# A change to a kernel

A Trainium2 kernel in raw Bass. Each change is traced through the code before it is run; then its result is given, and at the end why.

## The inputs

From the reference program:

~~~python
D_MODEL = 1024
BATCH = 1
SEQ = 1024
DEPTH = 1
DSWA_PATTERNS = ((128, 1), (512, 4), (2048, 16))
DSWA_GROUPS = 3
DSWA_HEADS = 4
DSWA_HEAD_DIM = 64
DSWA_BLOCK = 128
CONV_CH = 256
CONV_WIDTH = 31
GLA_HEADS = 4
GLA_DK = 64
GLA_DV = 128
GLA_GATE_RANK = 16
GLA_TAU = 16.0
GLA_CHUNK = 64
SB_HEADS = 4
SB_HEAD_DIM = 64
SB_BLOCK = 128
N_BRANCH = 4
D_FF = 4 * D_MODEL
NORM_EPS = 1e-6
A_QK = DSWA_GROUPS * DSWA_HEADS * DSWA_HEAD_DIM
A_OUT = DSWA_HEADS * DSWA_HEAD_DIM
C_QK = GLA_HEADS * GLA_DK
C_V = GLA_HEADS * GLA_DV
D_W = SB_HEADS * SB_HEAD_DIM
IN_SPLITS = (A_QK, A_QK, A_QK, 2 * CONV_CH, C_QK, C_QK, C_V, C_V, GLA_GATE_RANK, D_W, D_W, D_W, N_BRANCH * D_MODEL)
IN_WIDTH = sum(IN_SPLITS)
kernel_name = "hybrid_gated_parallel_mixer_block"
_drawn_inputs = setup_inputs
def setup_inputs(seed: int = 0) -> dict:
    key = jax.random.key(seed)
    ks = jax.random.split(key, 26)
    L, D = DEPTH, D_MODEL
    def nrm(k, shape, scale):
        return jax.random.normal(k, shape, jnp.float32) * scale
    def gain(k, shape):
        return 1.0 + nrm(k, shape, 0.05)
    return {
        "x": nrm(ks[0], (BATCH, SEQ, D), 1.0),
        "c": nrm(ks[1], (BATCH, D), 1.0),
        "w_ada": nrm(ks[2], (L, D, 6 * D), 0.5 * D ** -0.5),
        "b_ada": nrm(ks[3], (L, 6 * D), 0.02),
        "g_mix": gain(ks[4], (L, D)),
        "w_in": nrm(ks[5], (L, D, IN_WIDTH), D ** -0.5),
        "q_gain": gain(ks[6], (L, DSWA_HEAD_DIM)),
        "k_gain": gain(ks[7], (L, DSWA_HEAD_DIM)),
        "conv_w": nrm(ks[8], (L, CONV_WIDTH, CONV_CH), CONV_WIDTH ** -0.5),
        "conv_b": nrm(ks[9], (L, CONV_CH), 0.02),
        "conv_ln_g": gain(ks[10], (L, CONV_CH)),
        "conv_ln_b": nrm(ks[11], (L, CONV_CH), 0.02),
        "gla_w_gate": nrm(ks[12], (L, GLA_GATE_RANK, C_QK), GLA_GATE_RANK ** -0.5),
        "gla_b_gate": nrm(ks[13], (L, C_QK), 0.1),
        "gla_o_gain": gain(ks[14], (L, GLA_DV)),
        "w_br_a": nrm(ks[15], (L, A_OUT, D), A_OUT ** -0.5),
        "w_br_b": nrm(ks[16], (L, CONV_CH, D), CONV_CH ** -0.5),
        "w_br_c": nrm(ks[17], (L, C_V, D), C_V ** -0.5),
        "w_br_d": nrm(ks[18], (L, D_W, D), D_W ** -0.5),
        "w_out": nrm(ks[19], (L, D, D), D ** -0.5),
        "g_mlp": gain(ks[20], (L, D)),
        "w_up": nrm(ks[21], (L, D, D_FF), D ** -0.5),
        "w_down": nrm(ks[22], (L, D_FF, D), D_FF ** -0.5),
    }
def setup_inputs(seed=0):
    import zlib
    import numpy as np
    out = dict(_drawn_inputs(seed))
    spreads = {}
    factors = {'q_gain': 8.0,
     'k_gain': 8.0,
     'conv_b': 8.0,
     'conv_ln_g': 5.552,
     'conv_ln_b': 27.231,
     'gla_b_gate': 4.487,
     'gla_o_gain': 5.514}
    for name, (base, spread) in spreads.items():
        noise = np.random.default_rng([zlib.crc32(name.encode()), seed]).standard_normal(out[name].shape)
        drawn = base * np.exp(spread * noise) if base else spread * noise
        out[name] = __import__('jax').numpy.asarray(drawn.astype(out[name].dtype))
    for name, factor in factors.items():
        out[name] = (out[name] * factor).astype(out[name].dtype)
    return out
~~~

## The kernel

This version passes the check below. Parts that the changes do not touch are left out, as marked.

~~~python
from contextlib import ExitStack
import concourse.bass as bass
from concourse import mybir
F32 = mybir.dt.float32
F32R = mybir.dt.float32r
U8 = mybir.dt.uint8
I32 = mybir.dt.int32
ACT = mybir.ActivationFunctionType
ALU = mybir.AluOpType
AX = mybir.AxisListType
P = 128
D = 1024
S = 1024
KT = D // P
HALF = 512
NH = S // HALF
# ... lines 17 to 27 left out
Y_FIRST = [Y_A, Y_B, Y_C, Y_D, Y_TILES]
V_BADA, V_GMIX, V_GMLP, V_CB, V_LNG, V_LNB, V_BG, V_OG, V_QG, V_KG, V_C = 0, 48, 56, 64, 66, 68, 70, 72, 73, 74, 75
V_ROWS = V_C + KT
N_MOD = 48
M_SH1, M_SC1, M_GT1, M_SH2, M_SC2, M_GT2 = 0, 8, 16, 24, 32, 40
class Kernel:
    in_use = []
def sems(nc, ctx, *names):
    Kernel.in_use += [nc.alloc_semaphore(n) for n in names]
    return Kernel.in_use[-len(names):]
def recycle_semaphores(nc):
    nc.clear_and_free_semaphores(Kernel.in_use)
    Kernel.in_use = []
    nc.all_engine_barrier()
def feature_tiles(ap):
# ... lines 43 to 49 stand in the diff
        convw_rows = ctx.enter_context(nc.sbuf_tensor("convw_rows", [31, 2 * P], F32))
        ada = ctx.enter_context(nc.sbuf_tensor("ada", [P, 2, KT, HALF], F32))
        ada_sum = ctx.enter_context(nc.sbuf_tensor("ada_sum", [P, 4, HALF], F32))
        ps_t = ctx.enter_context(nc.psum_tensor("ps_t", [P, 4, HALF], F32))
        ps_v = ctx.enter_context(nc.psum_tensor("ps_v", [P, HALF], F32))
        ps_m = ctx.enter_context(nc.psum_tensor("ps_m", [P, HALF], F32))
        vec_zeroed, vec_in = sems(nc, ctx, "vec_zeroed", "vec_in")
        x_in = sems(nc, ctx, "x_in0", "x_in1")
# ... lines 58 to 64 stand in the diff
        vec = [
            (V_C, c[0].rearrange("(r p) -> r p", p=P)),
            (V_BADA, b_ada[0].rearrange("(r p) -> r p", p=P)), (V_GMIX, g_mix[0].rearrange("(r p) -> r p", p=P)),
            (V_GMLP, g_mlp[0].rearrange("(r p) -> r p", p=P)), (V_CB, conv_b[0].rearrange("(r p) -> r p", p=P)),
            (V_LNG, ln_g[0].rearrange("(r p) -> r p", p=P)), (V_LNB, ln_b[0].rearrange("(r p) -> r p", p=P)),
            (V_BG, b_gate[0].rearrange("(r p) -> r p", p=P)), (V_OG, o_gain),
# ... lines 71 to 74 left out
        def _(sp):
# ... lines 76 to 87 left out
            sp.dma_start(feature_tiles(k.xT_dram), xT[:, :, :]).then_inc(xt_out, 16)
            sp.wait_ge(xt_out, 16)
        @block.gpsimd
        def _(pool):
            nc.gpsimd.memset(k.ident[:, :], 0.0)
            nc.gpsimd.memset(k.ones[:, :], 1.0)
            nc.gpsimd.memset(k.eps[:, :], EPS)
            nc.gpsimd.memset(k.reach[:, :], 1.0).then_inc(const_step, 1)
            pool.wait_ge(const_step, 1)
            nc.gpsimd.affine_select(out=k.ident[:, :], in_=k.ident[:, :], compare_op=ALU.not_equal, fill=1.0,
# ... lines 98 to 104 stand in the diff
            for row, src in vec:
                act.dma_start(vec_rows[row:row + src.shape[0], :], src).then_inc(vec_in, 16)
            for row, src in ((V_QG, q_gain), (V_KG, k_gain)):
                for h in range(2):
                    act.dma_start(vec_rows[row:row + 1, 64 * h:64 * h + 64], src).then_inc(vec_in, 16)
            act.dma_start(convw_rows[:, :], conv_w[0]).then_inc(vec_in, 16)
            for g in range(2 * KT):
                act.wait_ge(turned, g + 1)
                tt, q = g // 2, g % 2
# ... lines 114 to 120 stand in the diff
            for a in range(2):
                for b in range(2):
                    nc.vector.memset(k.headsum[64 * a:64 * a + 64, 64 * b:64 * b + 64], 1.0 if a == b else 0.0)
            dve.wait_ge(vec_turned, 1)
            nc.vector.tensor_copy(k.cols[:, :], ps_v[:, 0:P]).then_inc(vec_taken, 1)
# ... lines 126 to 128 left out
            for n in range(N_ADA):
                dve.wait_ge(ada_in[n % 2], 16 * (n // 2 + 1))
                for kt in range(KT):
# ... lines 132 to 134 left out
                    else:
                        dve.wait_ge(ada_step, KT * n + kt)
                        ins = nc.vector.scalar_tensor_tensor(out=ada_sum[:, n], in0=ada[:, n % 2, kt], scalar=ck, in1=ada_sum[:, n],
                                                             op0=ALU.mult, op1=ALU.add)
                    ins.then_inc(ada_step, 1)
            dve.wait_ge(ada_done, 1)
# ... lines 141 to 149 stand in the diff
            pe.wait_ge(vec_in, 16 * n_vec)
            nc.tensor.transpose(ps_v[:, 0:P], vec_rows[:, :], k.ident[:, :]).then_inc(vec_turned, 1)
# ... lines 152 to 155 left out
            for g in range(2 * KT):
# ... lines 157 to 159 left out
                    pe.wait_ge(taken, g - 3)
                for a in range(4):
# ... lines 162 to 203 stand in the diff
                nc.vector.tensor_tensor(xn[:, t % 2], xT[:, t, :], rinv[:, :], ALU.mult).then_inc(scaled, 1)
                dve.wait_ge(scaled, t + 1)
                if t >= 2:
                    dve.wait_ge(lo_ready, t - 1)
                nc.vector.tensor_scalar(hf[:, t % 2], xn[:, t % 2], scale[:, t:t + 1], shift[:, t:t + 1], ALU.mult, ALU.add).then_inc(full_ready, 1)
        def gpsimd(self, pool):
            for t in range(KT):
# ... lines 211 to 220 stand in the diff
    with ExitStack() as ctx:
        raw = ctx.enter_context(nc.sbuf_tensor("pj_raw", [P, 2, KT, P], F32))
        w_hi = ctx.enter_context(nc.sbuf_tensor("pj_w_hi", [P, 2, KT, P], F32R))
        w_lo = ctx.enter_context(nc.sbuf_tensor("pj_w_lo", [P, 2, KT, P], F32R))
# ... lines 225 to 227 left out
        ps_m = ctx.enter_context(nc.psum_tensor("pj_ps_m", [P, HALF], F32))
        ada_in, ada_step, ada_done, mod_ready = sems(nc, ctx, "pj_ada_in", "pj_ada_step", "pj_ada_done", "pj_mod_ready")
        ada_view = w_ada[0].rearrange("(t p) n -> p t n", p=P)
        ps = ctx.enter_context(nc.psum_tensor("pj_ps", [P, 2, NH, HALF], F32))
        raw_in = [sems(nc, ctx, f"pj_raw_in{s}")[0] for s in range(2)]
        stored = [sems(nc, ctx, f"pj_stored{s}")[0] for s in range(2)]
        a_g = ctx.enter_context(nc.sbuf_tensor("cv_in", [P, 2 * C, S], F32))
        padded = ctx.enter_context(nc.sbuf_tensor("cv_padded", [P, C, PAD + S], F32))
        acc = ctx.enter_context(nc.sbuf_tensor("cv_acc", [P, C, S], F32))
        centred = ctx.enter_context(nc.sbuf_tensor("cv_centred", [P, C, S], F32))
        sq = ctx.enter_context(nc.sbuf_tensor("cv_sq", [P, C, S], F32))
        rinv = ctx.enter_context(nc.sbuf_tensor("cv_rinv", [P, S], F32))
        ps_stat = ctx.enter_context(nc.psum_tensor("cv_ps_stat", [P, NH, HALF], F32))
# ... lines 241 to 246 stand in the diff
        lo_ready = sems(nc, ctx, "pj_lo_ready")[0]
        multiplied = sems(nc, ctx, "pj_multiplied")[0]
        copied = sems(nc, ctx, "pj_copied")[0]
        block = ctx.enter_context(nc.Block())
        w_view = w_in[0].rearrange("(t p) n -> p t n", p=P)
        proj = k.proj
        def pairs(eng, body, after_loop=None, before_last=None):
            body(0, 0, P, first=True, mod=True)
# ... lines 255 to 265 left out
        def _(sp):
            def store(i, s, width):
                sp.wait_ge(copied, i * 4 + 2 * s + 2)
                sp.dma_start(proj[bass.ds(i * (2 * P) + s * P, width), :], out[0:width, s]).then_inc(stored[s], 16)
            def body(i, skip, width, first=False, mod=False):
                if mod:
                    ada_column = sp.snap(i * (ADA_CHUNK * P) + ADA_FIRST * P)
                for s in range(2 if width == P else 1):
                    if mod and s == 0 and not first:
                        sp.wait_ge(ada_step, i * KT)
                    if not first:
                        sp.wait_ge(lo_ready, i * 2 + s - 1)
                    src = COL_LOW if skip is None else i * (2 * P) + (s * P + skip)
                    sp.dma_start(raw[:, s, :, 0:width], w_view[:, :, bass.ds(src, width)]).then_inc(raw_in[s], 16)
# ... lines 280 to 292 left out
            sp.dma_start(feature_tiles(k.mix[Y_B * P:Y_C * P, :]), acc[:, :, :]).then_inc(cv_stored, 16)
# ... lines 294 to 297 left out
        def _(act):
            def split(i, s, width, first=False):
                act.wait_ge(raw_in[s], i * 16 + 16)
                if not first:
                    act.wait_ge(multiplied, i * 4 + 2 * s - 2)
                nc.scalar.activation(w_hi[:, s, :, 0:width], raw[:, s, :, 0:width], ACT.Copy).then_inc(hi_ready, 1)
            def copy(i, s, width, first=False):
                if not first:
                    act.wait_ge(stored[s], i * 16)
                for h in range(NH):
                    act.wait_ge(multiplied, i * 4 + 2 * s + h + 1)
                    nc.scalar.activation(out[0:width, s, h * HALF:(h + 1) * HALF], ps[0:width, s, h, :], ACT.Copy).then_inc(copied, 1)
            def body(i, first=False):
                for s in range(2):
                    copy(i - 1, s, P, first)
# ... lines 313 to 318 stand in the diff
            act.wait_ge(cv_loaded, 16)
            nc.scalar.activation(gate, gate, ACT.Sigmoid).then_inc(gated, 1)
# ... lines 321 to 326 left out
            nc.scalar.activation(sq[:, :, :].rearrange(flat), centred[:, :, :].rearrange(flat), ACT.Square).then_inc(squared, 1)
            copy(20, 0, RANK)
            act.wait_ge(var_done, 1)
            nc.scalar.activation(rinv[:, :], ps_stat[:, :, :].rearrange("p h c -> p (h c)"), ACT.Ln, scale=1.0 / CONV_CH,
                                 bias=k.eps[:, 0:1]).then_inc(rooted, 1)
            act.wait_ge(rooted, 1)
            nc.scalar.activation(rinv[:, :], rinv[:, :], ACT.Exp, scale=-0.5).then_inc(rooted, 1)
            for c in range(C):
                act.wait_ge(scaled, c + 1)
                nc.scalar.activation(sq[:, c, :], centred[:, c, :], ACT.Sigmoid).then_inc(swished, 1)
        @block.gpsimd
        def _(pool):
            def body(i, skip, width, first=False, mod=False):
                for s in range(2 if width == P else 1):
# ... lines 341 to 357 stand in the diff
                        pe.wait_ge(mod_ready, i)
                    for m in range(ADA_CHUNK):
                        last = nc.tensor.matmul(ps_m[:, m:m + 1], ada_sum[:, m * P:(m + 1) * P], k.ones[:, 0:1], start=True, stop=True)
                    last.then_inc(ada_done, 1)
            def statistic(values, done):
                for c in range(C):
                    for h in range(NH):
                        last = nc.tensor.matmul(ps_stat[:, h, :], k.ones[:, :], values[:, c, h * HALF:(h + 1) * HALF], start=(c == 0), stop=(c == C - 1))
# ... lines 366 to 370 left out
            pe.wait_ge(squared, 1)
            statistic(sq, var_done)
        @block.vector
        def _(dve):
            def modulation(i, first=False):
# ... lines 376 to 378 left out
                for kt in range(KT):
                    ck = k.cols[:, V_C + kt:V_C + kt + 1]
                    if kt == 0:
                        ins = nc.vector.tensor_scalar(ada_sum[:, :], ada[:, kt], ck, None, ALU.mult)
                    else:
                        dve.wait_ge(ada_step, i * KT + kt)
                        ins = nc.vector.scalar_tensor_tensor(out=ada_sum[:, :], in0=ada[:, kt], scalar=ck, in1=ada_sum[:, :],
                                                             op0=ALU.mult, op1=ALU.add)
                    ins.then_inc(ada_step, 1)
# ... lines 388 to 393 stand in the diff
            nc.vector.memset(padded[:, :, 0:PAD], 0.0).then_inc(padding, 1)
            dve.wait_ge(gated, 1)
            nc.vector.tensor_tensor(padded[:, :, PAD:PAD + S], a_g[:, 0:C, :], a_g[:, C:2 * C, :], ALU.mult).then_inc(padding, 1)
            dve.wait_ge(padding, 2)
            for j in range(CONV_WIDTH):
                for c in range(C):
                    if j == 0:
                        ins = nc.vector.tensor_scalar(acc[:, c, :], padded[:, c, 0:S], k.taps[:, c, 0:1],
# ... lines 402 to 408 left out
            for c in range(C):
                nc.vector.scalar_tensor_tensor(out=centred[:, c, :], in0=ps_stat[:, :, :].rearrange("p h c -> p (h c)"), scalar=-1.0 / CONV_CH,
                                               in1=acc[:, c, :], op0=ALU.mult, op1=ALU.add).then_inc(centred_ready, 1)
            dve.wait_ge(rooted, 2)
            for c in range(C):
                dve.wait_ge(centred_ready, c + 1)
                nc.vector.tensor_tensor(acc[:, c, :], centred[:, c, :], rinv[:, :], ALU.mult).then_inc(normed, 1)
            dve.wait_ge(squared, 1)
            for c in range(C):
                dve.wait_ge(normed, c + 1)
                nc.vector.tensor_scalar(centred[:, c, :], acc[:, c, :], k.cols[:, V_LNG + c:V_LNG + c + 1],
                                        k.cols[:, V_LNB + c:V_LNB + c + 1], ALU.mult, ALU.add).then_inc(scaled, 1)
            for c in range(C):
                dve.wait_ge(swished, c + 1)
                nc.vector.tensor_tensor(acc[:, c, :], centred[:, c, :], sq[:, c, :], ALU.mult).then_inc(cv_out, 1)
def split_product(nc, out, w_hi, w_lo, x_hi, x_lo, first=True, last=True):
    tiles = w_hi.shape[1]
    for t in range(tiles):
        begin, end = first and t == 0, last and t == tiles - 1
        nc.tensor.matmul(out, w_hi[:, t, :], x_hi[:, t, :], start=begin, stop=False)
        nc.tensor.matmul(out, w_hi[:, t, :], x_lo[:, t, :], start=False, stop=False)
        mm = nc.tensor.matmul(out, w_lo[:, t, :], x_hi[:, t, :], start=False, stop=end)
    return mm
def stage_merge(nc, k, w_in, w_br):
    Y_EARLY = Y_TILES - 4
    N_TILES = D // P
    with ExitStack() as ctx:
# ... lines 436 to 556 left out
        def _(pe):
            def body(n, first=False):
                for i in range(4):
# ... lines 560 to 570 left out
                    t0, t1 = Y_FIRST[i], Y_FIRST[i + 1]
# ... lines 572 to 609 left out
def stage_out(nc, k, w_out, m_hi, m_lo, xT, rinv):
    N_TILES = D // P
    with ExitStack() as ctx:
        raw = ctx.enter_context(nc.sbuf_tensor("wo_raw", [P, 2, KT, P], F32))
        w_hi = ctx.enter_context(nc.sbuf_tensor("wo_hi", [P, 2, KT, P], F32R))
        w_lo = ctx.enter_context(nc.sbuf_tensor("wo_lo", [P, 2, KT, P], F32R))
        m_raw = ctx.enter_context(nc.sbuf_tensor("wo_m_raw", [P, KT, S], F32))
        sq = ctx.enter_context(nc.sbuf_tensor("wo_sq", [P, 2, S], F32))
        ps = ctx.enter_context(nc.psum_tensor("wo_ps", [P, 2, NH, HALF], F32))
        ps_sq = ctx.enter_context(nc.psum_tensor("wo_ps_sq", [P, NH, HALF], F32))
# ... lines 620 to 622 left out
        hi_ready, lo_ready, m_hi_ready, m_lo_ready, multiplied, summed, squared, sq_summed, logged = sems(
# ... lines 624 to 645 left out
        def _(act):
# ... lines 647 to 651 left out
            def square(n):
# ... lines 653 to 677 left out
        def _(pe):
            def product(n, h, t0, t1):
                return split_product(nc, ps[:, n % 2, h, :], w_hi[:, n % 2, t0:t1, :], w_lo[:, n % 2, t0:t1, :],
                                     m_hi[:, t0:t1, h * HALF:(h + 1) * HALF], m_lo[:, t0:t1, h * HALF:(h + 1) * HALF],
                                     first=(t0 == 0), last=(t1 == KT))
# ... lines 683 to 696 left out
            for n in range(2, N_TILES):
                pe.wait_ge(lo_ready, n + 1)
                pe.wait_ge(summed, n - 1)
                for h in range(NH):
                    last = product(n, h, 0, KT)
                last.then_inc(multiplied, 1)
# ... lines 703 to 706 left out
        def _(dve):
            nc.vector.scalar_tensor_tensor(out=k.scale2[:, :], in0=k.mod[:, M_SC2:M_SC2 + KT], scalar=1.0,
                                           in1=k.cols[:, V_GMLP:V_GMLP + KT], op0=ALU.add, op1=ALU.mult)
            for t in range(KT):
                dve.wait_ge(m_hi_ready, t + 1)
                nc.vector.tensor_tensor(m_lo[:, t, :], m_raw[:, t], m_hi[:, t, :].bitcast(F32), ALU.subtract).then_inc(m_lo_ready, 1)
            for n in range(N_TILES):
                dve.wait_ge(x_in[n], 16)
                dve.wait_ge(multiplied, n + 1)
                nc.vector.scalar_tensor_tensor(out=xT[:, n, :], in0=ps[:, n % 2, :, :].rearrange("p h c -> p (h c)"),
                                               scalar=k.mod[:, M_GT1 + n:M_GT1 + n + 1], in1=xT[:, n, :],
                                               op0=ALU.mult, op1=ALU.add).then_inc(summed, 1)
def stage_mlp(nc, k, w_up, w_down, h_hi, h_lo, xT, rinv, scale, shift, out):
    BF = 4
    NB = D_FF // (BF * P)
    with ExitStack() as ctx:
        raw = ctx.enter_context(nc.sbuf_tensor("ff_raw", [P, 2, KT * P], F32))
        w_hi = ctx.enter_context(nc.sbuf_tensor("ff_hi", [P, 2, KT * P], F32R))
        w_lo = ctx.enter_context(nc.sbuf_tensor("ff_lo", [P, 2, KT * P], F32R))
        u_hi = ctx.enter_context(nc.sbuf_tensor("u_hi", [P, 2, BF, S], F32R))
        u_lo = ctx.enter_context(nc.sbuf_tensor("u_lo", [P, 2, BF, S], F32R))
        relu = ctx.enter_context(nc.sbuf_tensor("ff_relu", [P, 2, S], F32))
        square = ctx.enter_context(nc.sbuf_tensor("ff_square", [P, 2, S], F32))
        ps_u = ctx.enter_context(nc.psum_tensor("ff_ps_u", [P, 2, NH, HALF], F32))
        ps_d = ctx.enter_context(nc.psum_tensor("ff_ps_d", [P, 2, NH, HALF], F32))
        raw_in = sems(nc, ctx, "ff_in0", "ff_in1")
# ... lines 733 to 739 stand in the diff
        up_view = w_up[0].rearrange("(t p) n -> p t n", p=P)
        down_view = w_down[0].rearrange("(b t p) n -> p (b t) n", p=P, t=BF)
        def slot(t, s, width):
            return t[:, s, :].rearrange("p (t n) -> p t n", n=width)
# ... lines 744 to 753 left out
        def _(sp):
            def step(b, up, down, parity=None):
# ... lines 756 to 759 left out
                for f in range(n_up + (BF if down else 0)):
                    column = sp.snap(b * (BF * P) + (BF * P + f * P)) if f < n_up else None
                    if not (up and not down and f < 2):
                        sp.wait_ge(lo_ready, w0 + (f - 1))
# ... lines 764 to 771 left out
            for t in range(KT):
                sp.wait_ge(rows_ready[0], t + 1)
                sp.wait_ge(rows_ready[1], t + 1)
                sp.dma_start(out[0, t * P:(t + 1) * P, :], relu[:, t % 2]).then_inc(out_stored[t % 2], 16)
# ... lines 776 to 778 left out
        def _(act):
# ... lines 780 to 808 left out
            def hidden(b, f, free, slot_u, recycled):
# ... lines 810 to 812 left out
                nc.scalar.activation(relu[:, f % 2], ps_u[:, f % 2, :, :].rearrange("p h c -> p (h c)"), ACT.Relu).then_inc(relu_ready, 1)
# ... lines 814 to 816 left out
                nc.scalar.activation(u_hi[:, slot_u, f, :], relu[:, f % 2], ACT.Square).then_inc(u_hi_ready, 1)
            def step(b, up, down, parity=None):
                peeled = parity is None
# ... lines 820 to 829 stand in the diff
                        split_up(b, f + 2, "first" if not down else "later")
                    elif down:
# ... lines 832 to 849 left out
            for t in range(KT):
# ... lines 851 to 853 left out
                nc.scalar.activation(relu[:, t % 2, 0:HALF], ps_u[:, t % 2, 0, :], ACT.Copy).then_inc(rows_ready[0], 1)
        @block.gpsimd
        def _(pool):
            def low(s, count):
                pool.wait_ge(hi_ready, count)
                nc.gpsimd.tensor_tensor(w_lo[:, s], raw[:, s], w_hi[:, s].bitcast(F32), ALU.subtract).then_inc(lo_ready, 1)
            def step(b, up, down, parity=None):
                w0 = 0 if up and not down else b * 8 + 4
# ... lines 862 to 871 stand in the diff
                    if f < n_up:
                        pool.wait_ge(square_ready, b * 4 + (4 + f + 1))
                        pool.wait_ge(u_hi_ready, b * 4 + (4 + f + 1))
                        su = 1 - par(b, parity)
                        nc.gpsimd.tensor_tensor(u_lo[:, su, f, :], square[:, f % 2], u_hi[:, su, f, :].bitcast(F32),
                                                ALU.subtract).then_inc(u_lo_ready, 1)
# ... lines 878 to 881 left out
        def _(pe):
            def step(b, up, down, parity=None):
                w0 = 0 if up and not down else b * 8 + 4
# ... lines 885 to 891 stand in the diff
                        for h in range(NH):
                            last = split_product(nc, ps_u[:, f, h, :], slot(w_hi, f, P)[:, t:t + 1, :], slot(w_lo, f, P)[:, t:t + 1, :],
                                                 h_hi[:, t:t + 1, h * HALF:(h + 1) * HALF], h_lo[:, t:t + 1, h * HALF:(h + 1) * HALF],
# ... lines 895 to 897 left out
                for f in range(2 if opening else 0, n_up):
                    pe.wait_ge(lo_ready, w0 + (f + 1))
# ... lines 900 to 908 left out
                for q in range(BF):
                    pe.wait_ge(lo_ready, w0 + (n_up + q + 1))
                    hi, lo = slot(w_hi, q % 2, 2 * P), slot(w_lo, q % 2, 2 * P)
                    for m in range(2):
                        if not (parity is None and b == 0 and q == 0):
                            pe.wait_ge(summed, b * 8 + (2 * q + m - 1))
# ... lines 915 to 919 left out
            pe.wait_ge(summed, 8 * NB)
# ... lines 921 to 929 left out
        def _(dve):
            def step(b, up, down, parity=None):
                for f in range(BF if up else 0):
# ... lines 933 to 935 left out
                    nc.vector.tensor_tensor(square[:, f % 2], relu[:, f % 2], relu[:, f % 2], ALU.mult).then_inc(square_ready, 1)
                for n in range(KT if down else 0):
                    dve.wait_ge(down_done, b * 8 + (n + 1))
                    if not (parity is None and b == 0):
                        dve.wait_ge(summed, b * 8 + (n - 7))
# ... lines 941 to 954 stand in the diff
                if t >= 2:
                    dve.wait_ge(out_stored[t % 2], 16 * (t // 2))
                nc.vector.tensor_copy(relu[:, t % 2, HALF:D], ps_d[:, t % 2, 0, :]).then_inc(rows_ready[1], 1)
UNIT_STEP = (1, 4, 8)
A_HEADS = 4
E = 64
# ... lines 961 to 979 left out
def stage_window(nc, k):
    UNITS = [(g, u) for g in range(3) for u in range(8)]
    slopes = [2.0 ** (-8.0 * (i + 1) / 12) for i in range(12)]
    with ExitStack() as outer:
        qk = outer.enter_context(nc.sbuf_tensor("wa_qk", [P, 2 * A_TILES, S], F32))
        v_tok = outer.enter_context(nc.sbuf_tensor("wa_v_tok", [P, len(UNITS), A_HEADS * E], F32))
        bias = outer.enter_context(nc.sbuf_tensor("wa_bias", [P, 12, 2 * P], F32))
        with ExitStack() as ctx:
            vT = ctx.enter_context(nc.sbuf_tensor("wa_vT", [P, A_TILES, S], F32))
            sq = ctx.enter_context(nc.sbuf_tensor("wa_sq", [P, 2, S], F32))
            rinv = ctx.enter_context(nc.sbuf_tensor("wa_rinv", [P, 2, S], F32))
# ... lines 991 to 996 left out
            q_in, k_in, v_in, squared, summed, logged, rooted, normed, turned, v_copied, rel_ready, bias_scaled, bias_cut = sems(
# ... lines 998 to 1005 left out
            def _(act):
                nc.scalar.preload_act_table_set("natural_log_exp_and_others")
                def square(t):
# ... lines 1009 to 1013 left out
                for t in range(2 * A_TILES):
# ... lines 1015 to 1019 left out
                    nc.scalar.activation(rinv[:, t % 2], ps_n[:, t % 2, :, :].rearrange("p h c -> p (h c)"), ACT.Ln,
                                         scale=1.0 / E, bias=k.eps[:, 0:1]).then_inc(logged, 1)
# ... lines 1022 to 1077 left out
        with ExitStack() as ctx:
# ... lines 1079 to 1081 left out
            negmax = ctx.enter_context(nc.sbuf_tensor("wa_negmax", [P, 2, A_HEADS], F32))
# ... lines 1083 to 1156 left out
            def _(act):
                for n in range(N + 1):
                    if n < N:
                        act.wait_ge(negmax_ready, n + 1)
                        for h in range(A_HEADS):
                            nc.scalar.activation(prob[:, n % 2, head_slot(h), span(n)], prob[:, n % 2, head_slot(h), span(n)], ACT.Exp,
                                                 bias=negmax[:, n % 2, h:h + 1], scale=E ** -0.5,
                                                 accum_out=row[:, n % 4, A_HEADS * E + A_HEADS + h:A_HEADS * E + A_HEADS + h + 1]).then_inc(exped, 1)
                    if n >= 1:
# ... lines 1166 to 1169 left out
                        cols = A_HEADS * key_tiles(*UNITS[m])
# ... lines 1171 to 1181 left out
    with ExitStack() as ctx:
# ... lines 1183 to 1190 left out
        ps = ctx.enter_context(nc.psum_tensor("wm_ps", [P, 4, HALF], F32))
        part_in, step, exped, turned, copied, stored = sems(nc, ctx, "wm_part_in", "wm_step", "wm_exped", "wm_turned", "wm_copied", "wm_stored")
# ... lines 1193 to 1252 left out
def stage_gla(nc, k, w_gate):
    with ExitStack() as outer:
        def hold(name, shape, dt=F32):
            return outer.enter_context(nc.sbuf_tensor(name, shape, dt))
# ... lines 1257 to 1263 left out
        with ExitStack() as ctx:
# ... lines 1265 to 1271 left out
            ps = ctx.enter_context(nc.psum_tensor("gl_ps", [P, 2, NH, HALF], F32))
            ps_t = ctx.enter_context(nc.psum_tensor("gl_ps_t", [P, 4, HALF], F32))
            low_in, qk_in, v_in, pre_done, act_step, dve_step, carry_ready, turned, copied = sems(
# ... lines 1275 to 1308 left out
            def _(act):
# ... lines 1310 to 1315 left out
                for c in range(2):
                    last = nc.scalar.activation(pre[:, c, :], ps[:, c, :, :].rearrange("p h c -> p (h c)"), ACT.Identity,
                                                bias=k.cols[:, V_BG + c:V_BG + c + 1])
# ... lines 1319 to 1355 left out
        with ExitStack() as ctx:
            parts = ctx.enter_context(nc.sbuf_tensor("gl_parts", [P, 2, 2 * S], F32))
# ... lines 1358 to 1363 left out
            ps = ctx.enter_context(nc.psum_tensor("gl_ps_att", [P, 4, 2, HALF], F32))
# ... lines 1365 to 1449 left out
        with ExitStack() as late:
# ... lines 1451 to 1510 left out
            with ExitStack() as ctx:
                sq = ctx.enter_context(nc.sbuf_tensor("gn_sq", [P, 2, S], F32))
                rinv = ctx.enter_context(nc.sbuf_tensor("gn_rinv", [P, 2, S], F32))
                sig = ctx.enter_context(nc.sbuf_tensor("gn_sig", [P, 2, S], F32))
                ps = ctx.enter_context(nc.psum_tensor("gn_ps", [P, 2, NH, HALF], F32))
                squared, summed, act_step, used, stored = sems(nc, ctx, "gn_squared", "gn_summed", "gn_act_step", "gn_used", "gn_stored")
# ... lines 1517 to 1562 left out
def stage_stick(nc, k):
    with ExitStack() as outer:
        qk = outer.enter_context(nc.sbuf_tensor("sb_qk", [P, 4, S], F32))
        v_tok = outer.enter_context(nc.sbuf_tensor("sb_v_tok", [P, S // P, SB_HEADS * E], F32))
        with ExitStack() as ctx:
            vT = ctx.enter_context(nc.sbuf_tensor("sb_vT", [P, 2, S], F32))
            ps = ctx.enter_context(nc.psum_tensor("sb_ps_v", [P, 4, HALF], F32))
            loaded, q_loaded, turned, copied, scaled = sems(nc, ctx, "sb_loaded", "sb_q_loaded", "sb_turned", "sb_copied", "sb_scaled")
# ... lines 1571 to 1589 left out
        with ExitStack() as ctx:
# ... lines 1591 to 1606 left out
            def cols(n):
# ... lines 1608 to 1764 left out
def build(nc, a, out):
# ... lines 1766 to 1772 left out
    with ExitStack() as ctx:
# ... lines 1774 to 1776 left out
        k.ones = sb("ones", [P, P])
        k.headsum = sb("headsum", [P, P])
        k.reach = sb("reach", [P, P])
        k.cols = sb("cols", [P, P])
        k.taps = sb("taps", [P, 2, 31])
        k.mod = sb("mod", [P, N_MOD])
        k.scale1 = sb("scale1", [P, KT])
        k.scale2 = sb("scale2", [P, KT])
        k.eps = sb("eps", [P, 1])
# ... lines 1786 to 1795 stand in the diff
                stage_merge(nc, k, a["w_in"], [a["w_br_a"], a["w_br_b"], a["w_br_c"], a["w_br_d"]])
        x1T = sb("x1T", [P, KT, S])
# ... lines 1798 to 1800 left out
        with nc.sbuf_tensor("h2_hi", [P, KT, S], F32R) as h2_hi, nc.sbuf_tensor("h2_lo", [P, KT, S], F32R) as h2_lo:
            stage_mlp(nc, k, a["w_up"], a["w_down"], h2_hi, h2_lo, x1T, rinv2, k.scale2, k.mod[:, M_SH2:M_SH2 + KT], out)
# ... lines 1803 to 1817 left out
~~~

## The check

Each version is built for the chip and then run in the instruction-level simulator with its race detector on. The run must end, and the outputs must be finite and agree with the reference within bounds. A version can fail by a data race, a semaphore race, a deadlock, NaN or inf, wrong values, a read of memory that it has not written, or a refusal by the build. The simulator fills memory that was never written with NaN and refuses most reads of bytes that still belong to an earlier tile. The race detector takes semaphore waits and drains, with what follows from them, as order. Queue order serves between TensorE's matmuls and transposes, except in the row-tile case below; on another engine it does not order a compute instruction's write after an earlier compute instruction's read, whatever the distance. It also counts as data races, when nothing orders them, two engines on one PSUM bank and 32-partition quadrant, reads included; two matmuls from different row tiles of one tiling mode into one bank and quadrant; and two Pool instructions in which different Q7 cores both read or both write the same 16 partitions, the cores being counted from each operand's start partition. A wait on an engine's compute instruction covers its earlier compute instructions. Most reads of SBUF or PSUM bytes last written under another tensor's name are refused, padding included.

## Change 1, to the kernel above

~~~diff
--- before.py
+++ after.py
@@ -43,7 +43,7 @@
     return ap.rearrange("(t p) c -> p t c", p=P)
 ADA_FIRST = 2 * KT
 ADA_CHUNK = 2
-def stage_prepare(nc, k, x, c, w_ada, b_ada, g_mix, g_mlp, conv_w, conv_b, ln_g, ln_b, b_gate, o_gain, q_gain, k_gain, xT):
+def stage_prepare(nc, k, x, c, w_ada, b_ada, g_mix, g_mlp, conv_w, conv_b, ln_g, ln_b, b_gate, o_gain, q_gain, k_gain, xT, rinv):
     with ExitStack() as ctx:
         x_rows = ctx.enter_context(nc.sbuf_tensor("x_rows", [P, 2, D], F32))
         vec_rows = ctx.enter_context(nc.sbuf_tensor("vec_rows", [P, P], F32))
@@ -58,7 +58,9 @@
         ada_in = sems(nc, ctx, "ada_in0", "ada_in1")
         const_step, const_ready, turned, taken, vec_turned, vec_taken, ada_step, ada_done, mod_done, xt_out = sems(
             nc, ctx, "const_step", "const_ready", "turned", "taken", "vec_turned", "vec_taken", "ada_step", "ada_done", "mod_done", "xt_out")
-        norm = norm_parts(nc, k, ctx, "n1", xT, k.scale1, k.mod[:, M_SH1:M_SH1 + KT], k.h_hi, k.h_lo)
+        sq = ctx.enter_context(nc.sbuf_tensor("n1_sq", [P, 2, S], F32))
+        ps_sq = ctx.enter_context(nc.psum_tensor("n1_ps_sq", [P, NH, HALF], F32))
+        squared, sq_summed, logged = sems(nc, ctx, "n1_squared", "n1_sq_summed", "n1_logged")
         block = ctx.enter_context(nc.Block())
         x_view = x[0].rearrange("(t p) d -> p t d", p=P)
         ada_view = w_ada[0].rearrange("(t p) n -> p t n", p=P)
@@ -98,7 +100,6 @@
                                     base=0, pattern=[[-1, P]], channel_multiplier=1).then_inc(const_ready, 1)
             nc.gpsimd.affine_select(out=k.reach[:, :], in_=k.reach[:, :], compare_op=ALU.is_ge, fill=0.0,
                                     base=0, pattern=[[-1, P]], channel_multiplier=1).then_inc(const_ready, 1)
-            norm.gpsimd(pool)
         @block.scalar
         def _(act):
             act.wait_ge(vec_zeroed, 1)
@@ -114,7 +115,15 @@
                 nc.scalar.activation(xT[:, 4 * q:4 * q + 4, tt * P:(tt + 1) * P],
                                      ps_t[:, g % 4, :].rearrange("p (a b) -> p a b", a=4), ACT.Copy).then_inc(taken, 1)
             act.wait_ge(taken, 2 * KT)
-            norm.scalar(act, lambda t: None)
+            nc.scalar.preload_act_table_set("natural_log_exp_and_others")
+            for t in range(KT):
+                if t >= 2:
+                    act.wait_ge(sq_summed, t - 1)
+                nc.scalar.activation(sq[:, t % 2], xT[:, t, :], ACT.Square).then_inc(squared, 1)
+            act.wait_ge(sq_summed, KT)
+            nc.scalar.activation(rinv[:, :], ps_sq[:, :, :].rearrange("p h c -> p (h c)"), ACT.Ln, scale=1.0 / D, bias=k.eps[:, 0:1]).then_inc(logged, 1)
+            act.wait_ge(logged, 1)
+            nc.scalar.activation(rinv[:, :], rinv[:, :], ACT.Exp, scale=-0.5)
         @block.vector
         def _(dve):
             nc.vector.memset(vec_rows[:, :], 0.0).then_inc(vec_zeroed, 1)
@@ -141,9 +150,7 @@
             nc.vector.tensor_tensor(k.mod[:, 0:ADA_FIRST], ps_m[:, 0:ADA_FIRST], k.cols[:, V_BADA:V_BADA + ADA_FIRST], ALU.add).then_inc(mod_done, 1)
             dve.wait_ge(mod_done, 1)
             nc.vector.scalar_tensor_tensor(out=k.scale1[:, :], in0=k.mod[:, M_SC1:M_SC1 + KT], scalar=1.0,
-                                           in1=k.cols[:, V_GMIX:V_GMIX + KT], op0=ALU.add, op1=ALU.mult).then_inc(mod_done, 1)
-            dve.wait_ge(mod_done, 2)
-            norm.vector(dve)
+                                           in1=k.cols[:, V_GMIX:V_GMIX + KT], op0=ALU.add, op1=ALU.mult)
         @block.tensor
         def _(pe):
             pe.wait_ge(const_ready, 2)
@@ -162,42 +169,23 @@
                     last = nc.tensor.transpose(ps_t[:, g % 4, a * P:(a + 1) * P],
                                                x_rows[:, g // 2 % 2, (4 * (g % 2) + a) * P:(4 * (g % 2) + a + 1) * P], k.ident[:, :])
                 last.then_inc(turned, 1)
-            norm.tensor(pe)
+            for t in range(KT):
+                pe.wait_ge(squared, t + 1)
+                for h in range(NH):
+                    last = nc.tensor.matmul(ps_sq[:, h, :], k.ones[:, :], sq[:, t % 2, h * HALF:(h + 1) * HALF], start=(t == 0), stop=(t == KT - 1))
+                last.then_inc(sq_summed, 1)
             pe.wait_ge(ada_step, KT * N_ADA)
             for m in range(ADA_FIRST):
                 last = nc.tensor.matmul(ps_m[:, m:m + 1], ada_sum[:, m // 4, (m % 4) * P:(m % 4 + 1) * P], k.ones[:, 0:1], start=True, stop=True)
             last.then_inc(ada_done, 1)
-def norm_parts(nc, k, ctx, name, xT, scale, shift, h_hi, h_lo):
-    sq = ctx.enter_context(nc.sbuf_tensor(f"{name}_sq", [P, 2, S], F32))
-    rinv = ctx.enter_context(nc.sbuf_tensor(f"{name}_rinv", [P, S], F32))
-    xn = ctx.enter_context(nc.sbuf_tensor(f"{name}_xn", [P, 2, S], F32))
-    hf = ctx.enter_context(nc.sbuf_tensor(f"{name}_hf", [P, 2, S], F32))
-    ps = ctx.enter_context(nc.psum_tensor(f"{name}_ps", [P, NH, HALF], F32))
-    squared, summed, logged, rooted, scaled, hi_ready, full_ready, lo_ready = sems(
-        nc, ctx, *(f"{name}_{s}" for s in ("squared", "summed", "logged", "rooted", "scaled", "hi_ready", "full_ready", "lo_ready")))
+def apply_norm(nc, ctx, name, xT, rinv, scale, shift, h_hi, h_lo, xn, hf):
+    scaled, hi_ready, full_ready, lo_ready = sems(nc, ctx, *(f"{name}_{s}" for s in ("scaled", "hi_ready", "full_ready", "lo_ready")))
     class Parts:
-        def scalar(self, act, tile_there):
-            nc.scalar.preload_act_table_set("natural_log_exp_and_others")
-            for t in range(KT):
-                tile_there(t)
-                if t >= 2:
-                    act.wait_ge(summed, t - 1)
-                nc.scalar.activation(sq[:, t % 2], xT[:, t, :], ACT.Square).then_inc(squared, 1)
-            act.wait_ge(summed, KT)
-            nc.scalar.activation(rinv[:, :], ps[:, :, :].rearrange("p h c -> p (h c)"), ACT.Ln, scale=1.0 / D, bias=k.eps[:, 0:1]).then_inc(logged, 1)
-            act.wait_ge(logged, 1)
-            nc.scalar.activation(rinv[:, :], rinv[:, :], ACT.Exp, scale=-0.5).then_inc(rooted, 1)
+        def scalar(self, act):
             for t in range(KT):
                 act.wait_ge(scaled, t + 1)
                 nc.scalar.activation(h_hi[:, t, :], xn[:, t % 2], ACT.Identity, scale=scale[:, t:t + 1], bias=shift[:, t:t + 1]).then_inc(hi_ready, 1)
-        def tensor(self, pe, t0=0, t1=KT):
-            for t in range(t0, t1):
-                pe.wait_ge(squared, t + 1)
-                for h in range(NH):
-                    last = nc.tensor.matmul(ps[:, h, :], k.ones[:, :], sq[:, t % 2, h * HALF:(h + 1) * HALF], start=(t == 0), stop=(t == KT - 1))
-                last.then_inc(summed, 1)
         def vector(self, dve):
-            dve.wait_ge(rooted, 1)
             for t in range(KT):
                 if t >= 2:
                     dve.wait_ge(hi_ready, t - 1)
@@ -211,10 +199,12 @@
                 pool.wait_ge(full_ready, t + 1)
                 pool.wait_ge(hi_ready, t + 1)
                 nc.gpsimd.tensor_tensor(h_lo[:, t, :], hf[:, t % 2], h_hi[:, t, :].bitcast(F32), ALU.subtract).then_inc(lo_ready, 1)
-    return Parts()
+    parts = Parts()
+    parts.lo_ready = lo_ready
+    return parts
 CONV_CH = 256
 CONV_WIDTH = 31
-def stage_project(nc, k, w_in, w_ada):
+def stage_project(nc, k, w_in, w_ada, xT, rinv_x):
     PAD = CONV_WIDTH - 1
     C = CONV_CH // P
     CONV_PAIRS = R_CONV // 2 + C
@@ -241,6 +231,7 @@
         cv_loaded, gated, padding, tapped, mean_done, var_done, centred_ready, squared, rooted, normed, scaled, swished, cv_out, cv_stored = sems(
             nc, ctx, "cv_loaded", "cv_gated", "cv_padding", "cv_tapped", "cv_mean_done", "cv_var_done", "cv_centred_ready", "cv_squared",
             "cv_rooted", "cv_normed", "cv_scaled", "cv_swished", "cv_out", "cv_stored")
+        norm = apply_norm(nc, ctx, "n1", xT, rinv_x, k.scale1, k.mod[:, M_SH1:M_SH1 + KT], k.h_hi, k.h_lo, acc, sq)
         flat = "p c s -> p (c s)"
         gate = a_g[:, C:2 * C, :].rearrange(flat)
         hi_ready = sems(nc, ctx, "pj_hi_ready")[0]
@@ -313,6 +304,7 @@
                     split(i, s, P)
             split(0, 0, P, first=True)
             split(0, 1, P, first=True)
+            norm.scalar(act)
             body(1, first=True)
             with act.Fori(2, 17) as i:
                 body(i)
@@ -341,17 +333,33 @@
                     pool.wait_ge(hi_ready, i * 2 + s + 1)
                     nc.gpsimd.tensor_tensor(w_lo[:, s, :, 0:width], raw[:, s, :, 0:width],
                                             w_hi[:, s, :, 0:width].bitcast(F32), ALU.subtract).then_inc(lo_ready, 1)
+                if first:
+                    norm.gpsimd(pool)
             pairs(pool, body)
         @block.tensor
         def _(pe):
+            def product(s, h, width, t0=0, t1=KT):
+                return split_product(nc, ps[0:width, s, h, :], w_hi[:, s, t0:t1, 0:width], w_lo[:, s, t0:t1, 0:width],
+                                     k.h_hi[:, t0:t1, h * HALF:(h + 1) * HALF], k.h_lo[:, t0:t1, h * HALF:(h + 1) * HALF],
+                                     first=(t0 == 0), last=(t1 == KT))
+            def opening():
+                for t in range(KT):
+                    pe.wait_ge(norm.lo_ready, t + 1)
+                    for s in range(2):
+                        if t == 0:
+                            pe.wait_ge(lo_ready, s + 1)
+                        for h in range(NH):
+                            last = product(s, h, P, t, t + 1)
+                            if t == KT - 1:
+                                last.then_inc(multiplied, 1)
             def body(i, skip, width, first=False, mod=False):
-                for s in range(2 if width == P else 1):
+                if first:
+                    opening()
+                for s in range(0 if first else 2 if width == P else 1):
                     pe.wait_ge(lo_ready, i * 2 + s + 1)
                     for h in range(NH):
-                        if not first:
-                            pe.wait_ge(copied, i * 4 + 2 * s + h - 3)
-                        split_product(nc, ps[0:width, s, h, :], w_hi[:, s, :, 0:width], w_lo[:, s, :, 0:width],
-                                      k.h_hi[:, :, h * HALF:(h + 1) * HALF], k.h_lo[:, :, h * HALF:(h + 1) * HALF]).then_inc(multiplied, 1)
+                        pe.wait_ge(copied, i * 4 + 2 * s + h - 3)
+                        product(s, h, width).then_inc(multiplied, 1)
                 if mod:
                     pe.wait_ge(ada_step, i * KT + KT)
                     if not first:
@@ -388,6 +396,7 @@
                 dve.wait_ge(ada_done, i + 1)
                 nc.vector.tensor_tensor(k.mod[:, bass.ds(i * ADA_CHUNK + ADA_FIRST, ADA_CHUNK)], ps_m[:, 0:ADA_CHUNK],
                                         k.cols[:, bass.ds(i * ADA_CHUNK + (V_BADA + ADA_FIRST), ADA_CHUNK)], ALU.add).then_inc(mod_ready, 1)
+            norm.vector(dve)
             modulation(0, first=True)
             with dve.Fori(1, 16) as i:
                 modulation(i)
@@ -733,7 +742,7 @@
         (hi_ready, lo_ready, up_done, down_done, relu_ready, square_ready, u_hi_ready, u_lo_ready, summed, turned) = sems(
             nc, ctx, "ff_hi_ready", "ff_lo_ready", "ff_up_done", "ff_down_done", "ff_relu_ready", "ff_square_ready",
             "ff_u_hi_ready", "ff_u_lo_ready", "ff_summed", "ff_turned")
-        scaled, h_hi_ready, h_full_ready, h_lo_ready = sems(nc, ctx, "ff_scaled", "ff_h_hi_ready", "ff_h_full_ready", "ff_h_lo_ready")
+        norm = apply_norm(nc, ctx, "n2", xT, rinv, scale, shift, h_hi, h_lo, relu, square)
         out_stored = sems(nc, ctx, "ff_out_stored0", "ff_out_stored1")
         rows_ready = sems(nc, ctx, "ff_rows_ready_act", "ff_rows_ready_dve")
         block = ctx.enter_context(nc.Block())
@@ -820,10 +829,7 @@
                 if up and not down:
                     split_up(-1, 0, "first")
                     split_up(-1, 1, "first")
-                    for t in range(KT):
-                        act.wait_ge(scaled, t + 1)
-                        nc.scalar.activation(h_hi[:, t, :], relu[:, t % 2], ACT.Identity, scale=scale[:, t:t + 1],
-                                             bias=shift[:, t:t + 1]).then_inc(h_hi_ready, 1)
+                    norm.scalar(act)
                 for f in range(BF if up else 0):
                     hidden(b, f, not (peeled and b == -1 and f < 2), 1 - par(b, parity), not (peeled and b <= 0))
                     if f < 2:
@@ -862,10 +868,7 @@
                 if up and not down:
                     low(0, 1)
                     low(1, 2)
-                    for t in range(KT):
-                        pool.wait_ge(h_full_ready, t + 1)
-                        pool.wait_ge(h_hi_ready, t + 1)
-                        nc.gpsimd.tensor_tensor(h_lo[:, t, :], square[:, t % 2], h_hi[:, t, :].bitcast(F32), ALU.subtract).then_inc(h_lo_ready, 1)
+                    norm.gpsimd(pool)
                 n_up = BF if up else 0
                 n = n_up + (BF if down else 0)
                 for f in range(n):
@@ -885,7 +888,7 @@
                 n_up = BF if up else 0
                 opening = up and not down
                 for t in range(KT if opening else 0):
-                    pe.wait_ge(h_lo_ready, t + 1)
+                    pe.wait_ge(norm.lo_ready, t + 1)
                     for f in range(2):
                         if t == 0:
                             pe.wait_ge(lo_ready, f + 1)
@@ -941,14 +944,7 @@
                     nc.vector.scalar_tensor_tensor(out=xT[:, n, :], in0=ps_d[:, n % 2, :, :].rearrange("p h c -> p (h c)"),
                                                    scalar=k.mod[:, M_GT2 + n:M_GT2 + n + 1], in1=xT[:, n, :],
                                                    op0=ALU.mult, op1=ALU.add).then_inc(summed, 1)
-            for t in range(KT):
-                if t >= 2:
-                    dve.wait_ge(h_hi_ready, t - 1)
-                nc.vector.tensor_tensor(relu[:, t % 2], xT[:, t, :], rinv[:, :], ALU.mult).then_inc(scaled, 1)
-                dve.wait_ge(scaled, t + 1)
-                if t >= 2:
-                    dve.wait_ge(h_lo_ready, t - 1)
-                nc.vector.tensor_scalar(square[:, t % 2], relu[:, t % 2], scale[:, t:t + 1], shift[:, t:t + 1], ALU.mult, ALU.add).then_inc(h_full_ready, 1)
+            norm.vector(dve)
             all_steps(dve, step)
             for t in range(KT):
                 dve.wait_ge(turned, 2 * t + 2)
@@ -1786,10 +1782,10 @@
         with ExitStack() as front:
             k.h_hi = front.enter_context(nc.sbuf_tensor("h_hi", [P, KT, S], F32R))
             k.h_lo = front.enter_context(nc.sbuf_tensor("h_lo", [P, KT, S], F32R))
-            with nc.sbuf_tensor("xT", [P, KT, S], F32) as xT:
+            with nc.sbuf_tensor("xT", [P, KT, S], F32) as xT, nc.sbuf_tensor("rinv1", [P, S], F32) as rinv1:
                 stage_prepare(nc, k, a["x"], a["c"], a["w_ada"], a["b_ada"], a["g_mix"], a["g_mlp"], a["conv_w"], a["conv_b"],
-                              a["conv_ln_g"], a["conv_ln_b"], a["gla_b_gate"], a["gla_o_gain"], a["q_gain"], a["k_gain"], xT)
-            stage_project(nc, k, a["w_in"], a["w_ada"])
+                              a["conv_ln_g"], a["conv_ln_b"], a["gla_b_gate"], a["gla_o_gain"], a["q_gain"], a["k_gain"], xT, rinv1)
+                stage_project(nc, k, a["w_in"], a["w_ada"], xT, rinv1)
             stage_mixers(nc, k, a)
             recycle_semaphores(nc)
             with nc.sbuf_tensor("y_hi", [P, Y_TILES, S], F32R) as k.y_hi, nc.sbuf_tensor("y_lo", [P, Y_TILES, S], F32R) as k.y_lo:
~~~

### Trace

1. Hunks in order.
   - `stage_prepare` takes `rinv`. It gets its own `sq`, a two-bank `ps_sq` and three semaphores, and keeps only the statistics; the Pool part goes and DVE ends at `k.scale1`.
   - `norm_parts` becomes `apply_norm`: caller-supplied `xn`, `hf` and `rinv`, four semaphores, no `rooted` wait.
   - `stage_project` takes `xT` and `rinv_x`, and builds `norm` with `xn=acc`, `hf=sq`. Calls are added on Act, Pool and DVE. PE gets `product` and `opening`.
   - `stage_mlp` replaces its inline copy by `apply_norm(..., relu, square)`.
   - `build` keeps `xT` and a new `rinv1` alive through `stage_project`.

2. Prepare, Act and PE. For t=0,1 Act squares into slots 0 and 1. At t=2 it waits `sq_summed` 1, so PE has read slot 0; at t=7 it waits 6, which is tile 5 in slot 1. PE waits `squared` t+1 and sums into `ps_sq[:, h, :]`, one bank per h. Act waits `sq_summed` 8 before the Ln and `logged` 1 before the in-place Exp. The `act.wait_ge(taken, 2 * KT)` ahead of the xT reads remains. PSUM: `ps_t` 4, `ps_v` 1, `ps_m` 1, `ps_sq` 2 = 8 banks, as many as exist and the same total as with the old norm's two.

3. The final Exp and the `k.scale1` write lost their increments, and the `rooted` wait is gone. Are they ordered before `stage_project` reads them? The readers sit in a later `nc.Block()`. In the passing version Pool's `h_lo` tile 7 incremented `lo_ready` to 8, while DVE waited only to 6, and PE read that tile in the next stage's block with no wait on that semaphore. PE's wait there on Pool's weight subtractions covers that tile too, so this does not prove it, but the block end likely orders engine work across stages, and `rinv1`, `scale1` and `xT` cross at the same place.

4. Project, DVE norm. At t=0 it writes `acc[:,0]`, increments `scaled` to 1, waits it, and writes `sq[:,0]`. At t=2 it waits `hi_ready` 1, so Act has read `xn` slot 0. Its own earlier read of that slot, by tensor_scalar(0), is covered at t=1 by the wait on `scaled` 2, an increment of a later DVE instruction. `lo_ready` 1 then covers Pool's read of `hf` slot 0. At t=7 the waits are `hi_ready` 6 and `lo_ready` 6.

5. Tiles 6 and 7 are left without a wait inside the loop. Does the convolution overwrite `acc` too early? Its first write is at j=0, after `dve.wait_ge(gated, 1)`. Act increments `gated` well after `norm.scalar(act)`, so that wait covers Act's reads. DVE's own read of `acc` at t=7 precedes the two `padding` increments, and `dve.wait_ge(padding, 2)` covers it. Both halves of that suspicion are answered by waits.

6. Does Act's later `Square` into `sq` overtake Pool's read of `hf` tile 7? Pool increments norm `lo_ready` to 8. PE waits that in `opening` at t=7 before it increments `multiplied`, and Act's `copy(0, ...)` waits `multiplied` 1 or more in `body(1, first=True)`, ahead of that Square. The order follows through PE.

7. Pool. `if first: norm.gpsimd(pool)` stands outside the s loop, so it runs once, after both weight slots. It waits `full_ready` and `hi_ready` of the norm. All operands are SBUF and start at partition 0, legal for Pool.

8. `opening` on PE. At t=0 it waits norm `lo_ready` 1, then weight `lo_ready` 1 and 2, and starts four groups: s=0,1 by h=0,1. Each `ps[:, s, h, :]` is 512 fp32 = 2 KiB, one bank, so four interleaved groups do not share a bank. The Trainium skill's PSUM page says `first_mm` clears the bits of the whole bank on the quadrants written; here each start touches its own bank.
   - `split_product` sees one tile, so `begin` is true only for t0=0 and `end` only for t1=8; in between, nothing restarts.
   - `multiplied` rises 1..4 at t=7 in the order s0h0, s0h1, s1h0, s1h1, as before.
   - `h_hi` tile t: Pool waited Act's `hi_ready` t+1 before `lo_ready` t+1, so PE's wait carries both halves.

9. Later PE trips. The s loop is empty for `first`; other calls wait `copied` at `i*4+2*s+h-3`: for i=1, s=0, h=0 that is 1, s0h0 copied out; for s=1, h=1 it is 4. Act's split at i=1, s=0 waits `multiplied` 2, when all readings of slot 0 are done. At i=16, s=0 the count is 62, following the same rule.

10. Can the queues block one another? Act does split(0,0) and split(0,1), needing only SP loads, then waits `scaled` from DVE. DVE's norm precedes `modulation(0)` and needs Act's `hi_ready` and Pool's `lo_ready`. Pool's two weight subtractions need Act's splits, already issued. PE needs Pool. SP's i=1 ada load waits `ada_step` 8, from DVE after the norm, and nothing in the norm needs it. No cycle appears; the left-out SP lines are not used here.

11. `k.mod` overlap: norm reads columns 0..7; `modulation` writes from `ADA_FIRST` = 16 upward. Disjoint. Norm's Identity activation takes [P,1] scale and bias from SBUF, and `h_hi` is written as before.

12. Space in project. Constants are about 3 KiB, `h_hi` and `h_lo` 64, `xT` 32, `rinv1` 4: 103. Stage: raw and weights 24, conv buffers `a_g` 16, `padded` 8.2, `acc`, `centred`, `sq` 24, `rinv` 4. The left-out `out`, `ada` and `ada_sum` are, from their uses, about 8, 8 and 1. Near 196 KiB against the roughly 208 that the skill's SBUF page gives; over 10 KiB remain. PSUM: 4 + 1 + 2 = 7 banks. Semaphores in prepare plus project drop by one, and the `n1_` names differ.

13. MLP. `scaled`, `hi_ready`, `full_ready` and `lo_ready` map one to one to the removed four, with `relu` as `xn` and `square` as `hf` of the same [P, 2, S] shape. The PE wait uses `norm.lo_ready`, which is set on the returned object. The order on each queue does not change.

14. Names and lifetimes: `acc` and `sq` are written under `cv_acc` and `cv_sq` by DVE before Act or Pool reads them; `xT` and `rinv1` stay allocated until `stage_project` returns.

15. No fault was found. The riskiest access is the reuse of `acc` and `sq` as norm buffers; `dve.wait_ge(gated, 1)` and the chain norm `lo_ready` → `multiplied` → Act's `copy` close it. The main residual risk is the space total, which includes three left-out shapes. The forecast is that the version passes.

Verdict before the run: it passes the check (chance of passing: 88 in 100).

### Result

The version passed the check.

## Why change 1 passed

A near version read memory that it had not written, or went out of bounds:

~~~text
RuntimeError: Attempt to read data for sbuf tensor cv_rinv (id: 37) accessed memory that's uninitialized
~~~

From that version to this one:

~~~diff
--- before.py
+++ after.py
@@ -205,5 +205,5 @@
 CONV_CH = 256
 CONV_WIDTH = 31
-def stage_project(nc, k, w_in, w_ada, xT, rinv):
+def stage_project(nc, k, w_in, w_ada, xT, rinv_x):
     PAD = CONV_WIDTH - 1
     C = CONV_CH // P
@@ -232,5 +232,5 @@
             nc, ctx, "cv_loaded", "cv_gated", "cv_padding", "cv_tapped", "cv_mean_done", "cv_var_done", "cv_centred_ready", "cv_squared",
             "cv_rooted", "cv_normed", "cv_scaled", "cv_swished", "cv_out", "cv_stored")
-        norm = apply_norm(nc, ctx, "n1", xT, rinv, k.scale1, k.mod[:, M_SH1:M_SH1 + KT], k.h_hi, k.h_lo, acc, sq)
+        norm = apply_norm(nc, ctx, "n1", xT, rinv_x, k.scale1, k.mod[:, M_SH1:M_SH1 + KT], k.h_hi, k.h_lo, acc, sq)
         flat = "p c s -> p (c s)"
         gate = a_g[:, C:2 * C, :].rearrange(flat)
~~~

The likeliest place to break was a name. `stage_project` receives the inverse norm made by `stage_prepare` (`rinv1`, written there by the `Ln` and then the `Exp` with `scale=-0.5`), but its body also allocates `rinv = ctx.enter_context(nc.sbuf_tensor("cv_rinv", [P, S], F32))`.

Here the parameter is `rinv_x`, and `apply_norm(nc, ctx, "n1", xT, rinv_x, ...)` hands the prepared tensor to the norm.

In the near version the parameter was `rinv`. The local assignment rebinds it before the `apply_norm` line, so the norm got `cv_rinv`. Its first printed write is Act's `Ln` from `ps_stat`, in the convolution. DVE reaches `norm.vector(dve)` ahead of its convolution work and runs `nc.vector.tensor_tensor(xn[:, t % 2], xT[:, t, :], rinv[:, :], ALU.mult)`. The message names `cv_rinv` and uninitialized memory, not the instruction; this multiply is the likely reader.

The deciding rules are Python's rebinding of a name, seen in the code, and the check's refusal of unwritten bytes, seen in the message. The shapes are both `[P, S]`, so no shape test would catch it. What a chip would compute from those bytes was not run.

The trace in hindsight. The forecast was right. Not one step is false. Step 14 comes nearest to deciding it: `xT` and `rinv1` stay allocated until `stage_project` returns. Neither it nor step 1, which writes `rinv_x`, notes that the same function binds `rinv` to `cv_rinv`, so the risk that broke the near version was not examined.

Step 3 rests partly on inference: it takes the order at the block end as likely, and the passing version's unwaited `lo_ready` 8 does not prove it. The pass settles for the checker that `rinv1` and `scale1` cross safely.

Step 12 uses the left-out shapes of `out`, `ada` and `ada_sum`. Its sum recounts to about 196 KiB, and the build accepting the kernel settles the space doubt.

To carry over. When a change passes a tensor into a long function, check whether a later local assignment there reuses the parameter's name before the use, and confirm which tensor the helper really receives and who writes it first.
